# A change to a kernel

A Trainium2 kernel in raw Bass. Each change is traced through the code before it is run; then its result is given, and at the end why.

## The inputs

From the reference program:

~~~python
D_MODEL = 1024
BATCH = 1
SEQ = 256
DEPTH = 2
EPS = 1e-6
ROPE_THETA = 10000.0
MIX_WIDTH = 1024
RET_HEADS = 4
RET_HEAD_DIM = 128
RET_WIDTH = RET_HEADS * RET_HEAD_DIM
RET_CHUNK = 128
HGRN_HEADS = 4
HGRN_DK = 128
HGRN_DV = 128
HGRN_WIDTH = HGRN_HEADS * HGRN_DK
HGRN_CHUNK = 64
AB_IN = 4 * RET_WIDTH + 4 * HGRN_WIDTH
SB_HEADS = 4
SB_HEAD_DIM = 128
SB_WIDTH = SB_HEADS * SB_HEAD_DIM
DIFF_HEADS = 4
DIFF_QK_DIM = 64
DIFF_V_DIM = 128
DIFF_WIDTH = DIFF_HEADS * DIFF_V_DIM
CD_IN = 3 * SB_WIDTH + 3 * DIFF_WIDTH
Q_BLOCK = 128
N_GROUPS = 4
EXPERTS_PER_GROUP = 8
N_EXPERTS = N_GROUPS * EXPERTS_PER_GROUP
TOP_K = 2
EXPERT_FF = 512
ROW_BLOCK = 256
kernel_name = "hybrid_ret_hgrn2_stickbreak_diffattn_hiermoe"
F32 = jnp.float32
~~~

The reference program's inputs, by name, type and shape:

~~~text
x: float32 [1, 256, 1024]
positions: int32 [1, 256]
norm_mix: float32 [2, 1024]
norm_ffn: float32 [2, 1024]
w_in_ab: float32 [1, 1024, 4096]
w_out_ab: float32 [1, 1024, 1024]
ret_gnorm: float32 [1, 4, 128]
hgrn_lb_logits: float32 [3, 512]
hgrn_onorm: float32 [1, 4, 128]
w_in_cd: float32 [1, 1024, 3072]
w_out_cd: float32 [1, 1024, 1024]
diff_qnorm: float32 [1, 64]
diff_knorm: float32 [1, 64]
diff_lam_q1: float32 [1, 64]
diff_lam_k1: float32 [1, 64]
diff_lam_q2: float32 [1, 64]
diff_lam_k2: float32 [1, 64]
diff_subln: float32 [1, 128]
router_group_w: float32 [2, 1024, 4]
router_group_b: float32 [2, 4]
router_expert_w: float32 [2, 1024, 32]
router_expert_b: float32 [2, 32]
w_gate: float32 [2, 32, 1024, 512]
w_up: float32 [2, 32, 1024, 512]
w_down: float32 [2, 32, 512, 1024]
~~~

## The kernel

This version passes the check below. Parts that the changes do not touch are left out, as marked.

~~~python
from contextlib import ExitStack
import math
import numpy as np
import concourse.bass as bass
from concourse import mybir
ALU = mybir.AluOpType
ACT = mybir.ActivationFunctionType
F32 = mybir.dt.float32
I32 = mybir.dt.int32
AX = mybir.AxisListType.X
P = 128
SEQ = 256
D = 1024
LOG_EXP = "natural_log_exp_and_others"
TC = SEQ // P
KC = D // P
HEADS = 4
HD = 128
GROUP_W = HEADS * HD
# ... lines 20 to 23 left out
N_GROUPS = 4
PER_GROUP = 8
N_EXPERTS = N_GROUPS * PER_GROUP
FF = 512
FC = FF // P
TILE = 4
SLOTS = P // TILE
# ... lines 31 to 49 stand in the diff
GROUPS = 6
OVER_BUFFERS = RING // 2
SCRATCH = 1024
BIG = 1e30
LAM_INIT = 0.8 - 0.6 * math.exp(-0.3 * 1)
# ... lines 55 to 60 left out
TRI = 384
# ... lines 62 to 68 left out
ROOTS = ((2, 2), (20, 8), (28, 8), (2, 2), (2, 2), (44, 16), (44, 16), (44, 8), (2, 2))
def shape_constants():
    p = np.arange(P)[:, None]
    f128, f256 = np.arange(P)[None, :], np.arange(SEQ)[None, :]
    parts = {}
    inv = [1.0 / (np.float32(10000.0) ** (np.arange(0, d, 2, dtype=np.float32) / np.float32(d))) for d in (128, 64)]
    parts["gain_cols"] = np.zeros((P, 2 * KC))
# ... lines 76 to 91 stand in the diff
    where, at = {}, 0
    for name, a in parts.items():
        where[name] = (at, at + a.shape[1])
        at += a.shape[1]
    return np.ascontiguousarray(np.concatenate([a.astype(np.float32) for a in parts.values()], 1)), where
# ... lines 97 to 103 left out
def build(nc, t, where, const_width, stop_after=4):
    with ExitStack() as ctx:
        def sb(name, shape, dt=F32):
            return ctx.enter_context(nc.sbuf_tensor(name, shape, dt))
        def sem(name):
            return ctx.enter_context(nc.semaphore(name))
# ... lines 110 to 133 stand in the diff
            a, b = where[name]
            if b <= KEPT_CONSTS:
                return consts[:, a:b]
# ... lines 137 to 143 stand in the diff
        kT = part("mix", 1024, "p (h t) -> p h t", h=HEADS)
        q2T = part("mix", 1024, "p (h t) -> p h t", h=HEADS)
# ... lines 146 to 150 left out
        cumf = part("mix", 1024, "p (h t) -> p h t", h=HEADS)
        tmp = part("mix", 1024)
        st2 = part("mix", HEADS * TRI, "p (h n) -> p h n", h=HEADS)
        by_head = lambda a: a.rearrange("p (h t) -> p h t", h=HEADS)
        h_halves = h[:, :, :, :].rearrange("p a b s -> p a (b s)")
# ... lines 156 to 162 stand in the diff
        h_flat = h[:, :, :, :].rearrange("p a b s -> p (a b s)")
        sta = h_flat[:, 0:HEADS * TRI].rearrange("p (h n) -> p h n", h=HEADS)
        sbe = h_flat[:, HEADS * TRI:(HEADS + 1) * TRI]
        sbz = part("mix1", 2 * TRI, "p (b n) -> p b n", b=2)
        sbl = part("mix1", TRI)
# ... lines 168 to 174 left out
        selw = sb("selw", [P, TC, P])[:, :, :]
        spread = sb("spread", [P, TC, P])[:, :, :]
# ... lines 177 to 183 stand in the diff
        wtab = sb("wtab", [P, TC, N_EXPERTS + TILE])[:, :, :]
        picked = sb("picked", [P, TC, N_EXPERTS])[:, :, :]
        xT = mixed[:, 0, :].rearrange("p (c s) -> p c s", c=KC)
# ... lines 187 to 206 stand in the diff
                 "levels_ready", "scores_done", "st_ready", "pv_done", "sq_out", "out_used",
                 "roped", "turned", "turned_sb", "val_ready", "gate_sig", "gated", "mix_turned", "mixT_ready",
# ... lines 209 to 213 left out
        S = {n: sem(n) for n in names}
        proj_used = [sem(f"proj_used{i}") for i in range(2)]
        unit_landed = [sem(f"unit_landed{i}") for i in range(RING + WIDE)]
        over_landed = {(l, i): sem(f"over{l}_landed{i}") for l in range(2) for i in range(OVER_BUFFERS)}
        MOE_NAMES = ["sel_ready", "gathered", "xT_ready", "sig_ready", "act_ready",
                     "turned", "actT_ready", "y_ready", "y_half", "spread_done", "round_done",
                     "turn", "used", "placed"]
        M = {l: {n: sem(f"moe{l}_{n}") for n in MOE_NAMES} for l in range(2)}
        block = ctx.enter_context(nc.Block())
# ... lines 223 to 230 stand in the diff
            return unit_base(layer) + UNITS_IN[layer] + UNITS_OUT
        def unit_place(layer, n):
# ... lines 233 to 243 left out
        def last_use(layer, place):
            return max(i + 1 for i in range(unit_base(layer), moe_base(layer) + n_moe) if in_turn[i][2] == place)
# ... lines 246 to 252 left out
        def and_wait(eng, instruction, signal, value):
            instruction.then_inc(signal, 1)
            eng.wait_ge(signal, value)
        def proj(g):
            return psum[:, 2 * (g % 2):2 * (g % 2) + 2, :]
        def wait_projected(eng, n):
            eng.wait_ge(S["unit_used"], n if n <= UNITS_IN[0] else unit_base(1) + n - UNITS_IN[0])
        def flat(a):
            return a.rearrange("p a b -> p (a b)")
        def heads(a):
            return a.rearrange("p c (h d) -> p c h d", h=HEADS)
        @block.sync
        def _(sp):
# ... lines 266 to 269 left out
            def load_expert_unit(layer, u):
                quad, matrix, j = u // PER_QUAD, u // TILE % MATRICES, u % TILE
                w, rows = (("w_gate", KC), ("w_up", KC), ("w_down", FC))[matrix]
                if u == n_moe - 1:
                    n = expert_unit(layer, u)
                    sp.wait_ge(S["unit_used"], unit_free(layer, n))
                    for b, signal in enumerate((S["half_landed"], unit_landed[unit_place(layer, n)])):
                        sp.dma_start(slot(layer, n)[:, b * HALF:(b + 1) * HALF],
                                     t["quarters"][layer, 2, j, :, b * HALF:(b + 1) * HALF]).then_inc(signal, 16)
                elif (quad, matrix) in QUARTERED:
                    load_unit(layer, expert_unit(layer, u), lambda s: s, t["quarters"][layer, matrix, j])
                else:
                    src = t[w][layer, quad * TILE + j].rearrange("(p c) n -> p (c n)", c=rows)
                    load_unit(layer, expert_unit(layer, u), lambda s: s, src)
            def group_source(layer, quad, j):
                w, rows = (("w_gate", KC), ("w_up", KC), ("w_down", FC))[j // 2]
                part_ = slice((j % 2) * (rows // 2), (j % 2 + 1) * (rows // 2))
# ... lines 287 to 289 left out
            sp.dma_start(x[:, 0, :], x_in[:, 0, :]).then_inc(S["x_first_landed"], 16)
            sp.dma_start(consts[:, 0:FIRST_CONSTS], t["consts"][:, 0:FIRST_CONSTS]).then_inc(S["first_landed"], 16)
            sp.dma_start(x[:, 1, :], x_in[:, 1, :]).then_inc(S["x_second_landed"], 16)
            def load_in(layer, n):
                load_unit(layer, n, lambda s: s, t["w_in"][layer * UNITS_IN[0] + n])
            for b, signal in enumerate((S["begin_landed"], unit_landed[unit_place(0, 0)])):
# ... lines 296 to 302 stand in the diff
            sp.dma_start(masks0, t["consts"][:, KEPT_CONSTS:LAYER1_CONSTS]).then_inc(S["masks0_landed"], 16)
            for which, name in enumerate(("ret_gnorm", "hgrn_onorm")):
                sp.dma_start(retg[:, which, :], t[name].rearrange("a h d -> a (h d)").broadcast_to([P, GROUP_W])).then_inc(
# ... lines 306 to 333 stand in the diff
                with sp.If(count > SLOTS):
                    sp.wait_ge(S["unit_used"], mb + n_moe)
                    m = M[layer]
                    def over_group(n, quad, j):
                        if not (isinstance(n, int) and n == 0 and j < OVER_BUFFERS):
                            sp.wait_ge(m["used"], n * GROUPS + (j + 1 - OVER_BUFFERS))
                        sp.dma_start(group_buffer(j % OVER_BUFFERS), group_source(layer, quad, j)).then_inc(
# ... lines 341 to 354 left out
            for b in range(2):
                for tc in range(TC):
                    cols = slice(b * 512, (b + 1) * 512)
                    sp.wait_ge(S["finished"], 4 + 2 * b + tc + 1)
                    sp.dma_start(out[:, tc, cols], x[:, tc, cols]).then_inc(S["stored"], 16)
            sp.wait_ge(S["stored"], 16 * 2 * TC)
        ACC, GATE, UP, YB = 0, 4, 5, 6
        def wait_matrices(eng, layer, rnd, i, matrices):
            if isinstance(rnd, int):
                eng.wait_ge(S["unit_used"], i * PER_QUAD + (moe_base(layer) + matrices * TILE))
            else:
                eng.wait_ge(M[layer]["used"], (rnd - 1) * (QUADS * GROUPS) + i * GROUPS + 2 * matrices)
        def keep_busy(pe, times, bank, left, right):
# ... lines 368 to 377 stand in the diff
                               start=False, stop=False, skip_group_check=True)
            return mm
        def moe_pe(pe, layer, over, rnd):
            m = M[layer]
            n17, n16 = rnd * (QUADS + 1), rnd * QUADS
# ... lines 383 to 411 left out
            def matrix(i, matrix, out, inp, rows, width, halfway=lambda: None, quarterway=lambda: None):
# ... lines 413 to 417 left out
                last = (i, matrix) == (QUADS - 1, 2)
                for c in range(rows - per if last else rows):
                    if c == rows // 2:
                        halfway()
                    if c == rows // 4:
# ... lines 423 to 429 stand in the diff
                            if not quartered and c == 0 and n == 0:
                                wait_unit(pe, layer, units[e])
                            slots = slice(e * SLOTS, (e + 1) * SLOTS)
                            unit, at = (units[c // per], (e * per + c % per) * width) if quartered else (units[e], c * width)
# ... lines 434 to 436 left out
                            if not quartered and c == rows - 1 and n == width // 512 - 1:
                                mm.then_inc(S["unit_used"], 1)
                    if quartered and (c + 1) % per == 0:
# ... lines 440 to 446 stand in the diff
            if over:
                gather()
            else:
                gather_chunks(0, 2, YB + 1).then_inc(S["gather_begun"], 1)
# ... lines 451 to 453 left out
            def quad(i, last=False):
                first = not over and i == 0
                if first:
                    pe.wait_ge(S["xT_begun"], layer + 1)
                else:
# ... lines 459 to 467 stand in the diff
                matrix(i, 1, UP, xT, KC, FF)
                pe.wait_ge(m["sel_ready"], n17 + i + 2)
                gather(1 if last else KC // 2)
                pe.wait_ge(m["act_ready"], n16 + i + 1)
# ... lines 472 to 487 left out
            def last_half(n):
                if n == 0:
                    pe.wait_ge(S["half_landed"], 16 * (layer + 1))
                else:
                    wait_unit(pe, layer, expert_unit(layer, n_moe - 1))
                for e in range(TILE):
                    slots = slice(e * SLOTS, (e + 1) * SLOTS)
                    at = n * HALF + e * 512
                    mm = pe.matmul(psum[slots, YB + n, :], actT[:, FC - 1, slots],
                                   slot(layer, expert_unit(layer, n_moe - 1))[:, at:at + 512], start=False, stop=True)
# ... lines 498 to 504 stand in the diff
                last_half(1).then_inc(S["unit_used"], 1)
                with pe.Fori(0, OVER_ROUNDS) as r:
                    moe_pe(pe, layer, 1, r + 1)
                pe.wait_ge(m["y_ready"], 2 * QUADS * OVER_ROUNDS + y_all)
# ... lines 509 to 521 left out
        def moe_act(act, layer, over, rnd):
            m = M[layer]
            n17, n16 = rnd * (QUADS + 1), rnd * QUADS
# ... lines 525 to 534 left out
            def act_quad(i, last=False):
# ... lines 536 to 545 left out
                nc.scalar.copy(y_sb[:, 0:512], psum[:, YB, :]).then_inc(m["y_ready"], 1)
                if last:
                    wait_matrices(act, layer, rnd, i, 3)
                    nc.scalar.copy(y_sb[:, 512:1024], psum[:, YB + 1, :]).then_inc(m["y_ready"], 1)
            keep_gathered(n17 + 1, first=not over)
            with act.Fori(0, QUADS if over else QUADS - 1) as i:
# ... lines 552 to 560 stand in the diff
            STEPS = 1
# ... lines 562 to 583 left out
            def dve_quad(i, last=False):
# ... lines 585 to 596 left out
                if not last:
                    wait_matrices(dve, layer, rnd, i, 3)
                    nc.vector.tensor_copy(y_sb[:, 512:1024], psum[:, YB + 1, :]).then_inc(m["y_ready"], 1)
# ... lines 600 to 603 left out
        def add_experts(dve, layer):
            for n in range(2):
# ... lines 606 to 612 stand in the diff
            roots_asked.append((col, count))
# ... lines 614 to 620 left out
        def take_root(act, turn):
            col, count = ROOTS[len(roots_taken)]
# ... lines 623 to 679 left out
        def by_row(dst, banks):
            return nc.vector.tensor_tensor(dst.rearrange("p (h t) -> p h t", t=SEQ),
                                           flat(banks).rearrange("p (h t) -> p h t", t=SEQ),
                                           inv_row.unsqueeze(1).broadcast_to([P, HEADS, SEQ]), ALU.mult)
# ... lines 684 to 706 left out
        def _(pe):
# ... lines 708 to 776 left out
            def project_out(layer, meanwhile):
                for half in range(2):
# ... lines 779 to 793 left out
                    mm.then_inc(S["unit_used"], 1)
            def route_and_experts(layer):
# ... lines 796 to 804 stand in the diff
                start_sums(pe, layer, (0,))
# ... lines 806 to 813 stand in the diff
                mm = pe.matmul(psum[:, 5, 32:64], ones[:, 0:P], picked[:, 0, :], start=False, stop=True, skip_group_check=True)
# ... lines 815 to 819 left out
            pe.wait_ge(S["filler_ready"], 1)
# ... lines 821 to 834 left out
            def scores_hgrn(hd):
                pe.wait_ge(S["near_ready"], 1)
                bank = next_scores()
                def at(t):
# ... lines 839 to 843 left out
                for width, x_level in reversed(list(zip(LEVELS, levels))):
                    for lo in range(0, SEQ, 2 * width):
                        mid = lo + width
                        cols = at(mid) if width < P else P
# ... lines 848 to 894 left out
            def stick_sums(hd):
                pe.wait_ge(S["stick_l"], hd + 1)
                if hd >= 1:
# ... lines 898 to 906 stand in the diff
                    pe.wait_ge(S["diff_in"], hd)
# ... lines 908 to 929 left out
            def stick_attend():
                pe.wait_ge(S["val_ready"], 4)
                pe.wait_ge(S["stick_a"], HEADS)
                for hd in range(HEADS):
                    cols = slice(hd * HD, (hd + 1) * HD)
                    at = (hd % 2) * SEQ
                    bank = MIX_BANKS[1][1] + hd // 2
                    pe.matmul(psum[:, bank, at:at + SEQ], val[:, 0, cols], sta[:, hd, 0:SEQ], start=True, stop=False,
                              skip_group_check=True)
                    mm = pe.matmul(psum[:, bank, at + P:at + SEQ], val[:, 1, cols], sta[:, hd, SEQ:TRI], start=False, stop=True,
                                   skip_group_check=True)
# ... lines 941 to 965 left out
        def _(act):
# ... lines 967 to 1039 left out
            nc.scalar.activation(tmp, flat(psum[:, 4:6, :]), ACT.Square).then_inc(S["sq_out"], 1)
# ... lines 1041 to 1043 left out
            scaled(flat(qT), 7, ACT.Sigmoid).then_inc(S["gate_sig"], 1)
            finish_mixer(0)
            route(0)
            moe_act(act, 0, 0, 0)
# ... lines 1048 to 1055 stand in the diff
                act.wait_ge(S["turned_sb"], 5)
                nc.scalar.copy(small[0:1, 61:62], small[0:1, 60:61]).then_inc(proj_used[1], 1)
# ... lines 1058 to 1069 left out
            def diff_exp(hd):
                act.wait_ge(S["diff_max"], hd + 1)
                s = dss[:, hd % 2]
                at = 16 * (hd % 2)
# ... lines 1074 to 1079 left out
            def diff_keep(hd):
                act.wait_ge(S["diff_turned"], hd + 1)
                nc.scalar.copy(diff_aT[:, hd, :], psum[:, TURN_BANKS[hd], 0:TRI]).then_inc(S["diff_aT"], 1)
            diff_squares(0)
# ... lines 1084 to 1089 stand in the diff
            diff_exp(1)
            diff_exp(2)
# ... lines 1092 to 1116 left out
        def _(pool):
# ... lines 1118 to 1128 left out
        def _(dve):
            turn = InTurn(dve, S["dve_turn"])
            V = nc.vector
            def finish_mixer(layer):
                dve.wait_ge(S["mix_turned"], 2 * layer + 2)
                keep_mixT(layer, 1, V.tensor_copy).then_inc(S["mixT_ready"], 1)
                for tc in range(TC):
                    if tc == 0:
                        dve.wait_ge(S["out_first"], layer + 1)
                    else:
                        dve.wait_ge(S["unit_used"], moe_base(layer))
                    V.tensor_tensor(x[:, tc, :], x[:, tc, :], flat(psum[:, OUT_BANK[layer] + 2 * tc:OUT_BANK[layer] + 2 * tc + 2, :]),
                                    ALU.add).then_inc(S["added"], 1)
# ... lines 1142 to 1148 stand in the diff
                norm_root(dve, turn, 2 * layer + 1)
            def rope_by_head(src, dst, width, cols, t1, t2):
# ... lines 1151 to 1164 stand in the diff
                inverse_root(dve, V.tensor_scalar(r, r, 1.0 / width, EPS, ALU.mult, ALU.add), turn, col, count)
                return r
# ... lines 1167 to 1273 left out
            turn(V.tensor_tensor(lbw[:, 0, :], lbt[:, 0, :], lb4, ALU.mult))
            turn(V.tensor_scalar(lbw[:, 1, :], lbw[:, 0, :], -1.0, 1.0, ALU.mult, ALU.add))
# ... lines 1276 to 1281 stand in the diff
            wait_projected(dve, 1)
            and_wait(dve, by_row(tmp, proj(0)), S["f_scaled"], 1)
            V.memset(small[:, 4:5], 0.0).then_inc(proj_used[0], 1)
            dve.wait_ge(S["f_sig"], 1)
            for hd in range(HEADS):
                cols = slice(hd * SEQ, (hd + 1) * SEQ)
                V.tensor_scalar(tmp[:, cols], tmp[:, cols], lbw[:, 1, hd:hd + 1], lbw[:, 0, hd:hd + 1], ALU.mult, ALU.add)
                r = V.tensor_scalar(k2T[:, hd, :], cumf[:, hd, :], lbw[:, 1, hd:hd + 1], None, ALU.mult)
            turn(r)
            and_wait(dve, V.tensor_scalar(tmp, tmp, F_FLOOR, None, ALU.max), S["f_ready"], 1)
# ... lines 1292 to 1298 stand in the diff
                            sub[:, :, SUB // 2 - 1].unsqueeze(2).broadcast_to([P, HEADS * NSUB, SUB]),
                            ALU.subtract).then_inc(S["mid_in"], 1)
# ... lines 1301 to 1316 left out
            V.tensor_tensor(flat(near_q), flat(near_q), flat(q2T), ALU.mult).then_inc(S["near_ready"], 1)
# ... lines 1318 to 1321 left out
                r.then_inc(S["levels_ready"], 1)
# ... lines 1323 to 1329 stand in the diff
                dve.wait_ge(S["scores_done"], k + 1)
                V.tensor_tensor(dst, psum[:, 4 + k % 2, 0:TRI], table, ALU.mult).then_inc(S["st_ready"], 1)
            def silu_gate(g, dst):
                dve.wait_ge(S["gate_sig"], g - 5)
                for tc in range(TC):
                    part_ = dst[:, tc * 512:(tc + 1) * 512]
# ... lines 1336 to 1357 left out
            for hd in range(HEADS):
                if hd >= 2:
                    dve.wait_ge(S["pv_done"], hd - 1)
# ... lines 1361 to 1369 stand in the diff
            gated_norm(1, 4, GROUP_W)
# ... lines 1371 to 1374 left out
            moe_dve(dve, 0, 0, 0, gates)
# ... lines 1376 to 1389 stand in the diff
            def stick_in(hd):
# ... lines 1391 to 1404 left out
            def qk_norm_rope(n):
# ... lines 1406 to 1410 left out
                by = lambda a: a.rearrange("p c (h d) -> p c h d", d=64)
                y = tmp1.rearrange("p (c n d) -> p c n d", c=TC, d=64)
                and_wait(dve, V.tensor_tensor(y, by(proj(g)), r.rearrange("p (c n) -> p c n", c=TC).unsqueeze(3)
                                              .broadcast_to([P, TC, 8, 64]), ALU.mult), proj_used[g % 2], 5)
# ... lines 1415 to 1421 stand in the diff
                s = dss[:, hd % 2]
                and_wait(dve, V.scalar_tensor_tensor(s, psum[:, 6:8, 0:TRI], -SCALE_DIFF,
                                                     const("causal_add").unsqueeze(1).broadcast_to([P, 2, TRI]),
                                                     ALU.mult, ALU.subtract), S["diff_in"], hd + 1)
                at = 8 + 16 * (hd % 2)
                V.tensor_reduce(small[:, at:at + 2], s[:, :, 0:P], AX, ALU.min)
                V.tensor_reduce(small[:, at + 2:at + 4], s[:, :, P:TRI], AX, ALU.min).then_inc(S["diff_max"], 1)
            def diff_out(hd):
# ... lines 1430 to 1433 left out
                at = 12 + 16 * (hd % 2)
# ... lines 1435 to 1444 left out
            def diff_norm():
# ... lines 1446 to 1451 left out
                for tc in range(TC):
                    r = V.tensor_tensor(mixed[:, tc, GROUP_W:D].rearrange("p (h d) -> p h d", d=HD),
# ... lines 1454 to 1461 stand in the diff
            diff_in(0)
# ... lines 1463 to 1487 left out
PARAMS = ["x", "norm_ffn", "ret_gnorm", "hgrn_onorm", "w_gate", "w_up", "w_down"]
def laid_out(inputs):
    put = {n: np.ascontiguousarray(inputs[n]) for n in PARAMS}
    w_in, w_out = [], []
    for layer, pair in enumerate(("ab", "cd")):
# ... lines 1493 to 1495 left out
        for half in OUT_ORDER[layer]:
# ... lines 1497 to 1502 left out
    last = slice(N_EXPERTS - TILE, N_EXPERTS)
    put["quarters"] = np.stack([np.stack([quarters(inputs["w_gate"][l, :TILE], KC), quarters(inputs["w_up"][l, last], KC),
                                          quarters(inputs["w_down"][l, last], FC)]) for l in range(2)])
# ... lines 1506 to 1522 stand in the diff
    import concourse.bacc as bacc
    from concourse.bass_utils import run_bass_kernel_spmd
    nc = bacc.Bacc("TRN2", target_bir_lowering=False, num_devices=1, dynamic_dma_scratch_size=SCRATCH)
    consts, where = shape_constants()
# ... lines 1527 to 1532 stand in the diff
    t["out"] = nc.dram_tensor("out", (1, SEQ, D), F32, kind="ExternalOutput").ap()
# ... lines 1534 to 1536 left out
~~~

## The check

Each version is built for the chip and then run in the instruction-level simulator with its race detector on. The run must end, and the outputs must be finite and agree with the reference within bounds. A version can fail by a data race, a semaphore race, a deadlock, NaN or inf, wrong values, a read of memory that it has not written, or a refusal by the build. The simulator fills memory that was never written with NaN and refuses most reads of bytes that still belong to an earlier tile. The race detector takes semaphore waits and drains, with what follows from them, as order. Queue order serves between TensorE's matmuls and transposes, except in the row-tile case below; on another engine it does not order a compute instruction's write after an earlier compute instruction's read, whatever the distance. It also counts as data races, when nothing orders them, two engines on one PSUM bank and 32-partition quadrant, reads included; two matmuls from different row tiles of one tiling mode into one bank and quadrant; and two Pool instructions in which different Q7 cores both read or both write the same 16 partitions, the cores being counted from each operand's start partition. A wait on an engine's compute instruction covers its earlier compute instructions. Most reads of SBUF or PSUM bytes last written under another tensor's name are refused, padding included.

## Change 1, to the kernel above

~~~diff
--- before.py
+++ after.py
@@ -31,19 +31,19 @@
 QUADS = N_EXPERTS // TILE
 OVER_ROUNDS = SEQ // SLOTS - 1
 FIRST_CONSTS = 2 * KC + P + 96
-KEPT_CONSTS = FIRST_CONSTS + 2 * P + SEQ + 32 + N_EXPERTS
+KEPT_CONSTS = FIRST_CONSTS + 2 * P + 32 + N_EXPERTS + 2 * 36
 N_SMALL = 2
-TABLES = (("lbt", (3, HEADS)), ("dg", (2, 64)), ("dlam", (4, 64)), ("subln", (HD,)), ("gcol", (2, KC)), ("rw", (2, KC, 36)),
-          ("rb", (2, 36)))
+TABLES = ((("lbt", (3, HEADS)), ("gcol", (KC,)), ("rw", (KC, 36))),
+          (("dg", (2, 64)), ("dlam", (4, 64)), ("subln", (HD,)), ("gcol", (KC,)), ("rw", (KC, 36))))
 RING = 6
-WIDE = 5
+WIDE = 6
 UNIT = 4096
 HALF = UNIT // 2
 UNITS_IN = (8, 6)
 UNITS_OUT = 2
-PLACES_IN = ((0, 1, 2, 3, 4, 5, 0, 1), (2, 3, 4, 5, 0, 1))
-PLACES_OUT = (2, 3)
-PLACES_MOE = (4, 5, 0, 1, 6, 7, 8, 9, 2, 3, 10)
+PLACES_IN = ((0, 1, 2, 3, 4, 5, 0, 1), (4, 5, 0, 1, 2, 3))
+PLACES_OUT = ((2, 3), (4, 5))
+PLACES_MOE = ((4, 5, 0, 1, 2, 3, 10, 11, 6, 7, 8, 9), (0, 1, 2, 3, 4, 5, 10, 11, 6, 7, 8, 9))
 MATRICES = 3
 PER_QUAD = MATRICES * TILE
 QUARTERED = ((0, 0), (QUADS - 1, 1), (QUADS - 1, 2))
@@ -76,16 +76,17 @@
     parts["ident"] = (p == f128)
     parts["inv_freq"] = np.broadcast_to(np.concatenate(inv)[None, :], (P, 96))
     parts["before"] = (p < f128)
-    parts["from_on"] = (p >= f128)
-    parts["ones"] = np.ones((P, SEQ))
+    parts["ones"] = np.ones((P, P))
     parts["iota"] = np.broadcast_to(np.arange(1, SLOTS + 1)[None, :], (P, SLOTS))
     parts["falling"] = np.broadcast_to((N_EXPERTS - np.arange(N_EXPERTS))[None, :], (P, N_EXPERTS))
+    parts["router_b"] = np.zeros((P, 2 * 36))
     le = np.concatenate([p <= f256, p <= f128], 1)
     lt = np.concatenate([p < f256, p < f128], 1)
     rel = np.concatenate([f256 - p, f128 - p], 1).astype(np.float64)
     parts["decay"] = np.concatenate(
         [np.where(rel >= 0, (1 - 2.0 ** (-5 - h)) ** np.maximum(rel, 0), 0.0) * SCALE for h in range(HEADS)], 1)
     parts["causal_scale"] = le * SCALE
+    parts["from_on"] = (p >= f128)
     parts["strict_add"] = np.where(lt, 0.0, -BIG)
     low = p >= f128
     parts["causal_add"] = np.where(np.concatenate([low, np.ones((P, P), bool), low], 1), 0.0, -BIG)
@@ -110,24 +111,28 @@
         ring = sb("ring", [P, RING, UNIT])
         wide = sb("wide", [P, WIDE * UNIT])
         consts = sb("consts", [P, KEPT_CONSTS])
-        x = sb("x", [P, TC, D])
         h = sb("h", [P, TC, KC, P])
         mixed = sb("mixed", [P, TC, D])
         small = sb("small", [P, 96])
         pos_i = sb("pos_i", [P, TC], I32)
-        rope = sb("rope", [P, 2, TC, 96])
+        rope_kept = sb("rope_kept", [P, 2, TC, 32])
         psum = ctx.enter_context(nc.psum_tensor("psum", [P, 8, 512], F32))
-        arena_w = (WIDE - 1) * UNIT
+        arena_w = (WIDE - 2) * UNIT
+        BORDERS = {"last": arena_w, "final": arena_w + UNIT, "final0": arena_w + UNIT, "final1": arena_w + UNIT}
         taken = {}
         def part(who, width, shape=None, **dims):
             a = taken.get(who, 0)
             taken[who] = a + width
-            assert taken[who] <= (arena_w, UNIT)[who == "last"], (who, taken)
-            a += arena_w * (who == "last")
+            assert taken[who] <= (UNIT if who in BORDERS else arena_w), (who, taken)
+            a += BORDERS.get(who, 0)
             v = wide[:, a:a + width]
             return v.rearrange(shape, **dims) if shape else v
         hT = part("last", KC * SEQ, "p (c t) -> p c t", c=KC)
         gain = part("last", D)
+        x = part("final", TC * D, "p (c d) -> p c d", c=TC)
+        taken["final0"] = taken["final1"] = taken["final"]
+        rope = part("final0", 2 * TC * 96, "p (a c d) -> p a c d", a=2, c=TC)
+        scan_ones = part("final0", SEQ)
         def flat_pair(a):
             return a.rearrange("p a b -> p (a b)")
         def const(name):
@@ -137,7 +142,8 @@
             tables, start = (masks0, KEPT_CONSTS) if b <= LAYER1_CONSTS else (masks1, LAYER1_CONSTS)
             return tables[:, a - start:b - start]
         gain_cols = const("gain_cols").rearrange("p (l c) -> p l c", l=2)
-        ident, before, from_on = const("ident"), const("before"), const("from_on")
+        rb = const("router_b").rearrange("p (l n) -> p l n", l=2)
+        ident, before = const("ident"), const("before")
         ones = const("ones")
         sin_t, cos_t = rope[:, 0], rope[:, 1]
         qT = part("mix", 1024, "p (h t) -> p h t", h=HEADS)
@@ -156,7 +162,7 @@
         levels = [by_head(h_halves[:, 0, :]), by_head(h_halves[:, 1, :])]
         levels += [part("mix", 1024, "p (h t) -> p h t", h=HEADS) for _ in range(2)]
         near_q = part("last", 1024, "p (h t) -> p h t", h=HEADS)
-        LAYER1_CONSTS = where["strict_add"][0]
+        LAYER1_CONSTS = where["from_on"][0]
         masks0 = part("mix", LAYER1_CONSTS - KEPT_CONSTS)
         retg = part("mix", 2 * GROUP_W, "p (a n) -> p a n", a=2)
         taken["mix1"] = keep_mix
@@ -177,7 +183,7 @@
         sig = sb("sig", [P, FF])[:, :]
         y_sb = sb("y_sb", [P, D])[:, :]
         near_k = by_head(y_sb)
-        rt = sb("rt", [P, 512])[:, :]
+        rt = mixed[:, 1, 0:FF]
         diag = sel
         inv_row = flat_pair(selw)
         rank = sb("rank", [P, TC, N_EXPERTS + TILE])[:, :, :]
@@ -187,20 +193,21 @@
         act_h = mixed[:, 1, 0:FF].rearrange("p (c s) -> p c s", c=FC)
         actT = mixed[:, 1, FF:2 * FF].rearrange("p (c s) -> p c s", c=FC)
         lbw = sb("lbw", [P, 4, HEADS])
-        tables = sb("tables", [P, sum(math.prod(shape) for _, shape in TABLES)])
-        def table(wanted, names="abc"):
+        tables = [part(f"final{l}", sum(math.prod(shape) for _, shape in TABLES[l])) for l in range(2)]
+        def table(l, wanted, names="abc"):
             at = 0
-            for name, shape in TABLES:
+            for name, shape in TABLES[l]:
                 if name == wanted:
-                    v = tables[:, at:at + math.prod(shape)]
+                    v = tables[l][:, at:at + math.prod(shape)]
                     if len(shape) == 1:
                         return v
                     dims = " ".join(names[:len(shape)])
                     return v.rearrange(f"p ({dims}) -> p {dims}", **dict(zip(names, shape)))
                 at += math.prod(shape)
-        lbt, dg, dlam, subln, gcol, rw, rb = (table(name) for name, _ in TABLES)
+        lbt, dg, dlam, subln = table(0, "lbt"), table(1, "dg"), table(1, "dlam"), table(1, "subln")
+        gcol, rw = [[table(l, name) for l in range(2)] for name in ("gcol", "rw")]
         over_i = sb("over_i", [P, 2], I32)
-        names = ["small_landed", "begin_landed", "gather_begun", "xT_begun", "half_landed", "x_first_landed", "x_second_landed", "first_landed", "pos_landed", "lb_landed", "masks0_landed", "masks_landed", "consts_landed", "filler_ready", "gain_landed", "gain_used", "unit_used", "stored",
+        names = ["small_landed", "tables_landed", "sums_started", "begin_landed", "gather_begun", "xT_begun", "half_landed", "x_first_landed", "x_second_landed", "first_landed", "pos_landed", "lb_landed", "masks0_landed", "masks_landed", "consts_landed", "filler_ready", "gain_landed", "gain_used", "unit_used", "stored",
                  "act_turn", "dve_turn", "rope_args", "rope_ready", "pos_ready",
                  "squares", "normed", "x_start_turned", "hT_first", "hT_second", "hT_third", "diag_ready", "row_done", "f_scaled", "q_scaled", "lb_in", "lb_exp",
                  "f_sig", "f_ready", "f_log", "cum_ready", "q_sig", "mid_in", "mid_exp", "level_in", "level_exp", "near_ready",
@@ -223,8 +230,8 @@
         n_moe = QUADS * PER_QUAD
         in_turn = []
         for l in range(2):
-            in_turn += [(l, n, p) for n, p in enumerate(PLACES_IN[l] + PLACES_OUT)]
-            in_turn += [(l, UNITS_IN[l] + UNITS_OUT + u, PLACES_MOE[u % len(PLACES_MOE)]) for u in range(n_moe)]
+            in_turn += [(l, n, p) for n, p in enumerate(PLACES_IN[l] + PLACES_OUT[l])]
+            in_turn += [(l, UNITS_IN[l] + UNITS_OUT + u, PLACES_MOE[l][u % (RING + WIDE)]) for u in range(n_moe)]
         def unit_base(layer):
             return layer * (UNITS_IN[0] + UNITS_OUT + n_moe)
         def moe_base(layer):
@@ -296,7 +303,7 @@
                 sp.dma_start(slot(0, 0)[:, b * HALF:(b + 1) * HALF], t["w_in"][0, :, b * HALF:(b + 1) * HALF]).then_inc(signal, 16)
             sp.dma_start(pos_i[:, :], t["positions"]).then_inc(S["pos_landed"], 16)
             sp.dma_start(consts[:, FIRST_CONSTS:], t["consts"][:, FIRST_CONSTS:KEPT_CONSTS]).then_inc(S["consts_landed"], 16)
-            sp.dma_start(tables[:, :], t["tables"]).then_inc(S["lb_landed"], 16)
+            sp.dma_start(tables[0], t["tables0"]).then_inc(S["lb_landed"], 16)
             load_in(0, 1)
             load_in(0, 2)
             load_in(0, 3)
@@ -306,28 +313,36 @@
                     S["small_landed"], 16)
             for layer in range(2):
                 base = unit_base(layer)
-                for n in range(4 if layer == 0 else 0, UNITS_IN[layer]):
+                if layer == 1:
+                    for n in range(4):
+                        load_in(layer, n)
+                    sp.wait_ge(S["unit_used"], last_use(0, RING + WIDE - 1))
+                    sp.dma_start(tables[1], t["tables1"]).then_inc(S["tables_landed"], 16)
+                    sp.wait_ge(S["gain_used"], 1)
+                    sp.wait_ge(S["unit_used"], last_use(0, RING + WIDE - 2))
+                sp.dma_start(gain[:, :], t["norm_ffn"][layer:layer + 1, :].broadcast_to([P, D])).then_inc(S["gain_landed"], 16)
+                for n in range(4, UNITS_IN[layer]):
                     load_in(layer, n)
                 if layer == 1:
                     sp.wait_ge(S["finished"], 2 * TC)
                     sp.dma_start(masks1, t["consts"][:, LAYER1_CONSTS:]).then_inc(S["masks_landed"], 16)
-                if layer == 1:
-                    sp.wait_ge(S["gain_used"], 1)
-                    sp.wait_ge(S["unit_used"], last_use(0, RING + WIDE - 1))
-                sp.dma_start(gain[:, :], t["norm_ffn"][layer:layer + 1, :].broadcast_to([P, D])).then_inc(S["gain_landed"], 16)
                 for n in range(UNITS_OUT):
                     load_unit(layer, UNITS_IN[layer] + n, lambda s: s, t["w_out"][layer * UNITS_OUT + n])
                 mb = moe_base(layer)
-                for u in range(4):
+                for u in range(TILE):
                     load_expert_unit(layer, u)
                 sp.wait_ge(S["gated"], 2 + layer)
                 if layer == 1:
                     sp.wait_ge(S["mix_turned"], 4)
-                for u in range(4, 10):
+                for u in (8, 9, 10, 11, 4, 5):
                     load_expert_unit(layer, u)
                 sp.wait_ge(S["logits_done"], layer + 1)
                 sp.wait_ge(S["normed"], TC * (layer + 1))
-                for u in range(10, n_moe):
+                load_expert_unit(layer, 6)
+                sp.wait_ge(S["sums_started"], layer + 1)
+                sp.wait_ge(S["squares"], TC * (2 * layer + 2))
+                load_expert_unit(layer, 7)
+                for u in range(RING + WIDE, n_moe):
                     load_expert_unit(layer, u)
                 sp.wait_ge(S["route_ready"], layer + 1)
                 count = sp.value_load(over_i[0:1, layer:layer + 1], min_val=0, max_val=SEQ)
@@ -368,10 +383,10 @@
             for _ in range(times):
                 pe.matmul(psum[:, bank, 0:SEQ], left, right, start=True, stop=True, skip_group_check=True)
         def start_sums(pe, layer, banks):
-            pe.wait_ge(M[layer]["y_ready"], 2)
             for b in banks:
-                pe.matmul(psum[:, ACC + b, :], spread[:, 0, :], y_sb[:, 0:512], start=True, stop=False,
-                          skip_group_check=True)
+                mm = pe.matmul(psum[:, ACC + b, :], ident, x[:, b // 2, (b % 2) * 512:(b % 2 + 1) * 512], start=True, stop=False,
+                               skip_group_check=True)
+            return mm
         def spread_back(pe, tc, halves=(0, 1)):
             for n in halves:
                 mm = pe.matmul(psum[:, ACC + 2 * tc + n, :], spread[:, tc, :], y_sb[:, 512 * n:512 * (n + 1)],
@@ -423,7 +438,7 @@
                         quarterway()
                     if quartered and c % per == 0:
                         if last and c > 0:
-                            keep_busy(pe, 3, UP, ident, ones)
+                            keep_busy(pe, 3, UP, ident, consts[:, 0:SEQ])
                         wait_unit(pe, layer, units[c // per])
                     for n in range(width // 512):
                         for e in range(TILE):
@@ -440,7 +455,7 @@
                         mm.then_inc(S["unit_used"], 1)
             pe.wait_ge(m["sel_ready"], n17 + 1)
             if over:
-                pe.wait_ge(m["y_ready"], 2 * (n16 + 1))
+                pe.wait_ge(m["y_ready"], 2 * n16)
             else:
                 pe.wait_ge(S["normed"], TC * (layer + 1))
             count = None
@@ -459,9 +474,10 @@
                     pe.wait_ge(m["xT_ready"], (n17 + i) * 2 + 1)
                 matrix(i, 0, GATE, xT, KC, FF, halfway=lambda: pe.wait_ge(m["xT_ready"], (n17 + i) * 2 + 2),
                        quarterway=gather_rest if first else lambda: None)
-                pe.wait_ge(m["y_ready"], 2 * (n16 + i + 1))
-                for tc in range(TC):
-                    spread_back(pe, tc)
+                if not first:
+                    pe.wait_ge(m["y_ready"], 2 * (n16 + i))
+                    for tc in range(TC):
+                        spread_back(pe, tc)
                 if not last:
                     up_and_down(i)
             def up_and_down(i, last=False):
@@ -498,7 +514,7 @@
                 return mm
             def spread_half(n, tc):
                 spread_back(pe, tc, (n,)).then_inc(m["spread_done"], 1)
-            y_all = 2 * (QUADS + 1)
+            y_all = 2 * QUADS
             with pe.If(count > SLOTS):
                 up_and_down(QUADS - 1, last=True)
                 last_half(0).then_inc(m["y_half"], 1)
@@ -552,9 +568,6 @@
                 act_quad(i)
             if not over:
                 act_quad(QUADS - 1, last=True)
-        def clear_outputs(layer):
-            nc.vector.memset(y_sb, 0.0).then_inc(M[layer]["y_ready"], 1)
-            nc.vector.memset(flat(spread), 0.0).then_inc(M[layer]["y_ready"], 1)
         def moe_dve(dve, layer, over, rnd, after_one_hots=None):
             m = M[layer]
             n17, n16 = rnd * (QUADS + 1), rnd * QUADS
@@ -606,7 +619,7 @@
                 for tc in range(TC):
                     part_ = x[:, tc, 512 * n:512 * (n + 1)]
                     dve.wait_ge(M[layer]["spread_done"], 2 * n + tc + 1)
-                    nc.vector.tensor_tensor(part_, part_, psum[:, ACC + 2 * tc + n, :], ALU.add).then_inc(S["finished"], 1)
+                    nc.vector.tensor_copy(part_, psum[:, ACC + 2 * tc + n, :]).then_inc(S["finished"], 1)
         roots_asked, roots_taken = [], []
         def inverse_root(dve, instruction, turn, col, count):
             assert ROOTS[len(roots_asked)] == (col, count)
@@ -796,9 +809,9 @@
                 def logits(tc):
                     for c in range(KC):
                         mm = pe.matmul(psum[:, 4, tc * 36:(tc + 1) * 36], hT[:, c, tc * P:(tc + 1) * P],
-                                       rw[:, layer, c, :], start=c == 0, stop=c == KC - 1)
+                                       rw[layer][:, c, :], start=c == 0, stop=c == KC - 1)
                     return mm
-                pe.wait_ge(S["router_ready"], 2)
+                pe.wait_ge(S["router_ready"], layer + 1)
                 pe.wait_ge(S["xT_first"], layer + 1)
                 logits(0)
                 turn_x(pe, layer, 1)
@@ -806,8 +819,8 @@
                 pe.wait_ge(S["xT_second"], layer + 1)
                 pe.wait_ge(S["xT_third"], layer + 1)
                 logits(1).then_inc(S["logits_done"], 1)
-                start_sums(pe, layer, (1, 2, 3))
-                keep_busy(pe, 5, 7, ident, ones)
+                start_sums(pe, layer, (1, 2, 3)).then_inc(S["sums_started"], 1)
+                keep_busy(pe, 5, 7, ident, consts[:, 0:SEQ])
                 pe.wait_ge(S["picked_ready"], layer + 1)
                 both = picked.rearrange("p c e -> p (c e)")
                 pe.matmul(psum[:, 5, 0:64], before, both, start=True, stop=False, skip_group_check=True)
@@ -898,9 +911,9 @@
                     pe.wait_ge(S["stick_arg"], hd)
                 else:
                     pe.wait_ge(S["diff_aT"], 2)
-                pe.matmul(psum[:, 5, 0:SEQ], from_on, sbl[:, 0:SEQ], start=True, stop=False, skip_group_check=True)
+                pe.matmul(psum[:, 5, 0:SEQ], const("from_on"), sbl[:, 0:SEQ], start=True, stop=False, skip_group_check=True)
                 pe.matmul(psum[:, 5, P:SEQ], ones[:, 0:P], sbl[:, SEQ:TRI], start=False, stop=True, skip_group_check=True)
-                mm = pe.matmul(psum[:, 5, SEQ:TRI], from_on, sbl[:, SEQ:TRI], start=True, stop=True, skip_group_check=True)
+                mm = pe.matmul(psum[:, 5, SEQ:TRI], const("from_on"), sbl[:, SEQ:TRI], start=True, stop=True, skip_group_check=True)
                 mm.then_inc(S["stick_r"], 1)
             def diff_scores(hd):
                 if hd >= 1:
@@ -1048,8 +1061,6 @@
             take_over_rounds(0)
             nc.scalar.preload_act_table_set(LOG_EXP)
             begin_act(act, turn, 1)
-            act.wait_ge(S["lam_dot"], 1)
-            nc.scalar.activation(small[:, 40:42], small[:, 40:42], ACT.Exp).then_inc(S["lam_exp"], 1)
             def keep_keys():
                 wait_projected(act, 12)
                 nc.scalar.copy(flat(kT), flat(proj(11))).then_inc(S["turned_sb"], 1)
@@ -1084,6 +1095,8 @@
             take_root(act, turn)
             diff_squares(1)
             keep_turned(q2T, 3)
+            act.wait_ge(S["lam_dot"], 1)
+            nc.scalar.activation(small[:, 40:42], small[:, 40:42], ACT.Exp).then_inc(S["lam_exp"], 1)
             take_root(act, turn)
             keep_turned(k2T, 4)
             diff_exp(0)
@@ -1142,7 +1155,6 @@
                     if tc == 0:
                         V.memset(wtab.rearrange("p c e -> p (c e)"), 0.0)
                         V.memset(rank.rearrange("p c e -> p (c e)"), 0.0)
-                        clear_outputs(layer)
                 dve.wait_ge(S["added"], 2 * layer + 2)
                 dve.wait_ge(S["x_turned"], TC * layer + 2)
                 keep_xT(layer, 1, slice(1, 2), V.tensor_copy).then_inc(S["xT_third"], 1)
@@ -1151,14 +1163,16 @@
                 half = width // 2
                 n = GROUP_W // width
                 x1, x2 = src[:, :, :, 0:half], src[:, :, :, half:width]
-                for_all = lambda tab: tab[:, :, cols].unsqueeze(2).broadcast_to([P, TC, n, half])
-                c, s = for_all(cos_t), for_all(sin_t)
+                for_all = lambda tab: tab.unsqueeze(2).broadcast_to([P, TC, n, half])
+                c, s = for_all(cols[:, 1]), for_all(cols[:, 0])
                 turn(V.tensor_tensor(t1, x1, c, ALU.mult))
                 turn(V.tensor_tensor(t2, x2, s, ALU.mult))
                 turn(V.tensor_tensor(dst[:, :, :, 0:half], t1, t2, ALU.subtract))
                 turn(V.tensor_tensor(t1, x2, c, ALU.mult))
                 turn(V.tensor_tensor(t2, x1, s, ALU.mult))
                 return V.tensor_tensor(dst[:, :, :, half:width], t1, t2, ALU.add)
+            def gain_router(l):
+                V.tensor_tensor(rw[l], rw[l], gcol[l].unsqueeze(2).broadcast_to([P, KC, 36]), ALU.mult).then_inc(S["router_ready"], 1)
             def inverse_rms(squares, col, count, width):
                 r = small[:, col:col + count]
                 turn(V.tensor_reduce(r, squares, AX, ALU.add))
@@ -1276,6 +1290,8 @@
             dve.wait_ge(S["rope_ready"], 1)
             turn(V.tensor_tensor(cos_t, cos_t, cos_t, ALU.mult))
             turn(V.tensor_scalar(cos_t, cos_t, -2.0, 1.0, ALU.mult, ALU.add))
+            turn(V.memset(scan_ones, 1.0))
+            turn(V.tensor_copy(rope_kept[:, :, :, :], rope[:, :, :, 64:96]))
             by_ret = rope[:, :, :, 0:64]
             turn(V.tensor_tensor(by_ret, by_ret, small[:, 2:4].unsqueeze(1).unsqueeze(3).broadcast_to([P, 2, TC, 64]), ALU.mult))
             keep_row(dve, turn, 0)
@@ -1292,7 +1308,7 @@
             dve.wait_ge(S["f_log"], 1)
             dve.wait_ge(S["consts_landed"], 16)
             for hd in range(HEADS):
-                r = V.tensor_tensor_scan(cumf[:, hd, :], ones, tmp[:, hd * SEQ:(hd + 1) * SEQ], 0.0, ALU.mult, ALU.add)
+                r = V.tensor_tensor_scan(cumf[:, hd, :], scan_ones, tmp[:, hd * SEQ:(hd + 1) * SEQ], 0.0, ALU.mult, ALU.add)
             and_wait(dve, r, S["cum_ready"], 1)
             sub = flat(cumf).rearrange("p (i s) -> p i s", s=SUB)
             V.tensor_tensor(tmp.rearrange("p (i s) -> p i s", s=SUB), sub,
@@ -1323,7 +1339,7 @@
             def rope_ret(g, col):
                 wait_projected(dve, g + 1)
                 t12 = tmp.rearrange("p (a c h d) -> p a c h d", a=2, c=TC, h=HEADS)
-                and_wait(dve, rope_by_head(heads(proj(g)), heads(mixed[:, :, col:col + GROUP_W]), HD, slice(0, 64),
+                and_wait(dve, rope_by_head(heads(proj(g)), heads(mixed[:, :, col:col + GROUP_W]), HD, rope[:, :, :, 0:64],
                                            t12[:, 0], t12[:, 1]), S["roped"], g - 1)
                 V.memset(small[:, 4:5], 0.0).then_inc(proj_used[g % 2], 1)
             def mask(k, dst, table):
@@ -1361,9 +1377,7 @@
                 mask(3 + hd, st[:, hd % 2, :], decay(hd))
             mask(7, st2[:, 3, :], const("causal_scale"))
             dve.wait_ge(S["small_landed"], 16 * N_SMALL)
-            for l in range(2):
-                V.tensor_tensor(rw[:, l], rw[:, l], gcol[:, l, :].unsqueeze(2).broadcast_to([P, KC, 36]),
-                                ALU.mult).then_inc(S["router_ready"], 1)
+            gain_router(0)
             gated_norm(0, 6, 0)
             silu_gate(6, flat(kT))
             gate_it(0, kT, 0)
@@ -1376,14 +1390,7 @@
             take_over_rounds(0)
             add_experts(dve, 0)
             begin_dve(dve, turn, 1)
-            for i in range(2):
-                turn(V.tensor_tensor(dlam[:, 2 * i, :], dlam[:, 2 * i, :], dlam[:, 2 * i + 1, :], ALU.mult))
-                r = V.tensor_reduce(small[:, 40 + i:41 + i], dlam[:, 2 * i, :], AX, ALU.add)
-            and_wait(dve, r, S["lam_dot"], 1)
-            dve.wait_ge(S["lam_exp"], 1)
             neg_lam = small[:, 42:43]
-            turn(V.tensor_tensor(neg_lam, small[:, 41:42], small[:, 40:41], ALU.subtract))
-            turn(V.tensor_scalar(neg_lam, neg_lam, -LAM_INIT, None, ALU.add))
             key_scale = small[:, 38:40]
             turn(V.tensor_scalar(key_scale, small[:, 2:4], SCALE, None, ALU.mult))
             keep_row(dve, turn, 1)
@@ -1415,7 +1422,7 @@
                 turn(V.tensor_tensor(tmp1.rearrange("p (n d) -> p n d", d=64), tmp1.rearrange("p (n d) -> p n d", d=64),
                                      dg[:, n, :].unsqueeze(1).broadcast_to([P, 16, 64]), ALU.mult))
                 t12 = tmp2.rearrange("p (a c h d) -> p a c h d", a=2, c=TC, d=32)
-                and_wait(dve, rope_by_head(y, by(mixed[:, :, n * GROUP_W:(n + 1) * GROUP_W]), 64, slice(64, 96),
+                and_wait(dve, rope_by_head(y, by(mixed[:, :, n * GROUP_W:(n + 1) * GROUP_W]), 64, rope_kept,
                                            t12[:, 0], t12[:, 1]), S["roped"], 3 + n)
             def diff_in(hd):
                 dve.wait_ge(S["scores_done"], 8 + hd + 1)
@@ -1454,8 +1461,17 @@
                                         mixed[:, tc, GROUP_W:D].rearrange("p (h d) -> p h d", d=HD),
                                         subln[:, :].unsqueeze(1).broadcast_to([P, HEADS, HD]), ALU.mult)
                 r.then_inc(S["gated"], 1)
+            dve.wait_ge(S["tables_landed"], 16)
             qk_norm_rope(0)
+            for i in range(2):
+                turn(V.tensor_tensor(dlam[:, 2 * i, :], dlam[:, 2 * i, :], dlam[:, 2 * i + 1, :], ALU.mult))
+                r = V.tensor_reduce(small[:, 40 + i:41 + i], dlam[:, 2 * i, :], AX, ALU.add)
+            r.then_inc(S["lam_dot"], 1)
+            gain_router(1)
             qk_norm_rope(1)
+            dve.wait_ge(S["lam_exp"], 1)
+            turn(V.tensor_tensor(neg_lam, small[:, 41:42], small[:, 40:41], ALU.subtract))
+            turn(V.tensor_scalar(neg_lam, neg_lam, -LAM_INIT, None, ALU.add))
             wait_projected(dve, 11)
             and_wait(dve, by_row(flat(qT), proj(10)), proj_used[0], 6)
             dve.wait_ge(S["masks_landed"], 16)
@@ -1506,17 +1522,17 @@
     final = put["quarters"][:, 2, 3].reshape(2, P, TILE, 2, 512)
     put["quarters"][:, 2, 3] = final.transpose(0, 1, 3, 2, 4).reshape(2, P, UNIT)
     every = lambda a: np.broadcast_to(a.reshape(1, -1), (P, a.size))
-    by_row = lambda a: a.reshape(2, KC, P, -1).transpose(2, 0, 1, 3).reshape(P, -1)
-    tables = {
-        "lbt": inputs["hgrn_lb_logits"].reshape(3, HEADS, P).transpose(2, 0, 1).reshape(P, -1),
-        "dg": np.concatenate([every(inputs["diff_qnorm"]), every(inputs["diff_knorm"])], 1),
-        "dlam": np.concatenate([every(inputs["diff_lam_" + n]) for n in ("q1", "k1", "q2", "k2")], 1),
-        "subln": every(inputs["diff_subln"]),
-        "gcol": by_row(inputs["norm_ffn"]),
-        "rw": by_row(np.concatenate([inputs["router_group_w"], inputs["router_expert_w"]], 2)),
-        "rb": every(np.concatenate([inputs["router_group_b"], inputs["router_expert_b"]], 1)),
-    }
-    put["tables"] = np.concatenate([tables[name] for name, _ in TABLES], 1)
+    by_row = lambda a: a.reshape(KC, P, -1).transpose(1, 0, 2).reshape(P, -1)
+    for l in range(2):
+        tables = {
+            "lbt": inputs["hgrn_lb_logits"].reshape(3, HEADS, P).transpose(2, 0, 1).reshape(P, -1),
+            "dg": np.concatenate([every(inputs["diff_qnorm"]), every(inputs["diff_knorm"])], 1),
+            "dlam": np.concatenate([every(inputs["diff_lam_" + n]) for n in ("q1", "k1", "q2", "k2")], 1),
+            "subln": every(inputs["diff_subln"]),
+            "gcol": by_row(inputs["norm_ffn"][l]),
+            "rw": by_row(np.concatenate([inputs["router_group_w"][l], inputs["router_expert_w"][l]], 1)),
+        }
+        put[f"tables{l}"] = np.concatenate([tables[name] for name, _ in TABLES[l]], 1)
     put["positions"] = inputs["positions"].reshape(TC, P).T
     return {f"in_{n}": np.ascontiguousarray(a) for n, a in put.items()}
 def kernel(**inputs):
@@ -1527,6 +1543,8 @@
     arrays = laid_out(inputs)
     a, b = where["gain_cols"]
     consts[:, a:b] = inputs["norm_mix"].reshape(2, KC, P).transpose(2, 0, 1).reshape(P, 2 * KC)
+    a, b = where["router_b"]
+    consts[:, a:b] = np.concatenate([inputs["router_group_b"], inputs["router_expert_b"]], 1).reshape(1, -1)
     arrays["in_consts"] = consts
     t = {n[3:]: nc.dram_tensor(n, a.shape, mybir.dt.from_np(a.dtype), kind="ExternalInput").ap()
          for n, a in arrays.items()}
~~~

### Trace

1. Hunks in order.
- Constants: `WIDE` 5 to 6, `KEPT_CONSTS`, per-layer `TABLES`, new place lists.
- `shape_constants`: `ones` is 128 wide, `from_on` moves behind `causal_scale`, `router_b` is added.
- Buffers: `x`, `rope`, `scan_ones` and both tables go to "final" in `wide`; `rope_kept` is added; `rt` becomes `mixed[:, 1, 0:FF]`.
- Semaphores: `tables_landed`, `sums_started`.
- SP: the loads are reordered, with units 6 and 7 late.
- PE: `start_sums` uses `ident` and `x`; the first `spread_back` goes; `y_ready` counts drop by 2; `keep_busy` reads `consts[:, 0:SEQ]`.
- `clear_outputs` goes; `add_experts` copies.
- Router gain is per layer; `dlam`/`lam_exp` move later; rope tables are passed as views.
- Host arrays are split per layer.

2. Space. Before: ring 98304 B, wide 81920, consts 816·4=3264, x 8192, rope 1536, rt 2048, tables 1188·4=4752, in all 200016 B. After: ring 98304, wide 98304, consts 632·4=2528, `rope_kept` 512, in all 199648 B. The rest is unchanged, so the total falls by 368 B. Semaphores grow by two names and one `unit_landed`; the visible lists stay under the 256 on the core, of which some are reserved.

3. Does "final" fit one unit of 4096? `x` takes 2048. "final0" adds 384+256+308=948, giving 2996. "final1" adds 128+256+128+8+288=808, giving 2856. "last" keeps 2048+1024+1024=4096. Both asserts hold. `arena_w` stays 4·4096. In "mix1", `masks1` grows by the 128 columns of `from_on`; the other sizes are left out, so that total cannot be formed.

4. Constants. FIRST is 16+128+96=240. KEPT is 240+128+128+32+32+72=632, exactly the end of `router_b`. `masks0` holds decay 1536 plus `causal_scale` 384 and ends at `from_on`. `consts[:, 0:SEQ]` spans 16 columns of the second DMA, which the old `ones` needed too; its products go to filler banks. PE reads `from_on` after `stick_l`; DVE passes `wait_ge(S["masks_landed"], 16)` before the stick work that leads there.

5. Places. `x` starts at arena_w+UNIT, which is place 11. Unit u=7 lands there in both layers, so the expert weights overwrite the residual. Is that a loss? `start_sums` puts `x[:, b//2, (b%2)*512:...]` through `ident` into ACC bank b with `start=True`. Later `spread_back` adds, and `tensor_copy` brings bank `2*tc+n` back to `x[:, tc, 512n:]`. The indices match, b=2·tc+n. The residual is carried once, so the copy rightly replaces the add.

6. Is every reader of `x` finished before unit 7 lands? SP waits `logits_done`, `normed` 2(layer+1), `sums_started` layer+1, `squares` 4 then 8. `sums_started` sits on bank 3's matmul, after banks 0 to 2 and `turn_x` on PE, and the Trainium skill (TensorE page) states that matmuls complete in program order. In layer 0, `rw[0]` is covered by `logits_done`; rope and `scan_ones` were read by DVE long before `picked`/`added`. The bodies that increment `squares` and `normed` are left out; two per norm and two norms per layer give 4 and 8.

7. Does `start_sums` read `x` after the mixer add, having lost its `y_ready` wait? It follows `turn_x(pe, layer, 1)`, which must read `x[:, 1]` and so follow both adds. In layer 1 the DVE reads of the projection banks belong to those same adds, so writing bank 0 is ordered too; in layer 0 PE's wait on `xT_first` orders it.

8. Writing `x` back: the last user of place 11 in layer 0 is u=91 (91 mod 12 = 7), an up unit of quad 7. DVE waits `spread_done`, later on PE. Overflow rounds load ring buffers only. Places 10 and 11 are outside the ring, and `x` is not needed until the copy.

9. Other places. Layer 0 loads in-units at 4,5,0,1 last, out-units at 2,3, u0..3 at 4,5,0,1, u4,5 at 2,3. Units 8 to 11 go to the arena after `gated`; u6 takes place 10 after `logits_done` and `normed`, freeing `hT` and `gain`. Layer 1: in 4,5,0,1,2,3, out 4,5, u0..3 at 0..3, u4,5 at 4,5. Each waits only on an earlier use. Unit 12 reuses unit 0's place, and u=95 takes place 9. PE consumes gate units 0 to 3 first, so the late unit 7 closes no cycle.

10. SP in layer 1 loads four units, waits for u=91's and u=90's uses and `gain_used` 1, then loads the last two. Could `gain_used` need in-units 4 or 5? Its increment is left out; the count 1 and its guarding of layer 0's gain place it at layer 0's norm. `tables1` lands above `x`, columns 2048 to 2855, disjoint from the DVE copy.

11. `y_ready` counts. The two memset increments are gone. Quad 0 yields 2, so quad i waits 2(n16+i). At i=1 that is 2; at i=7, 14; the end waits `2*QUADS`=16. The over round rnd=1 waits 16 in the gather and at i=0, where the last quad's result is spread. `first` excludes over, so that spread is kept. All counts shift by the removed 2.

12. Do `y_sb` and `spread` still need the memsets? The first `spread_back` comes at quad 1, after a full `y_sb` from banks 6 and 7. The code that fills `spread` is left out; its shape is that of transposed `selw`, whole tiles. The layer 1 write of `y_sb` by ACT follows PE work behind layer 0's `spread_done`.

13. `rt` over `mixed[:, 1, 0:FF]`: DVE passes `wait_ge(S["mix_turned"], 2*layer+2)` in `finish_mixer` before routing, so the mixer values have been read. `act_h` later overwrites the same bytes. DVE queue order does not order that write after `gates`' reads of `rt`. The write follows PE's gate and up matrices, and PE waits `sel_ready` n17+1, a DVE increment at or after the one-hots. Whether the last read of `rt` precedes such an increment, or carries a `turn`, is in left-out lines. This stays the open risk.

14. Tables. DVE waits `tables_landed` 16 before `dg`, `dlam`, `rw[1]`, `subln`. `gain_router(0)` and `(1)` give `router_ready` 1 and 2, and PE waits layer+1. `rw[layer][:, c, :]` is [P, 36]. `gcol` [P, 8] unsqueezes correctly. The host concatenates in `TABLES[l]` order with matching widths.

15. Lambda. DVE: rope 0, `lam_dot`, rope 1, wait `lam_exp`. ACT: root, `diff_squares(1)`, `keep_turned(q2T, 3)`, wait `lam_dot`, Exp, root. `keep_turned` needs only rope 0, which precedes `lam_dot`; rope 1's root follows the Exp. No cycle. The wait on the second reduce covers the first. Columns 40 to 42 miss the roots at 28..35 and 44 on, and `key_scale` at 38..39.

16. Rope. `cols[:, 1]` is cosine and `cols[:, 0]` sine, [P, TC, half], broadcast over heads. `rope_kept` is copied after `turn` on the cosine, before unit 7 destroys `rope`. The scan reads `scan_ones` [P, 256], set under `turn`.

17. Weighing: no printed line gives a fault. The riskiest new access is unit 7's DMA over `x`, closed by `sp.wait_ge(S["sums_started"], layer + 1)` with the `squares` and `normed` waits. What remains is the `rt`/`act_h` overlap and the unseen "mix1" total, neither shown to fail. The forecast is a pass, with a data race as the next likeliest result.

Verdict before the run: it passes the check (chance of passing: 77 in 100).

### Result

The version passed the check. It also gave the right result on a Trainium2 chip.

## Why change 1 passed

A near version failed with a data race:

~~~text
RaceCondition: Single-core race (core 0)
READ(wide) without proper synchronization with prior op WRITE(wide) that updates tables_landed to 16, but this READ only waited on tables_landed >= 0. The prior op is SDMA packets on HWDGE queue of SP (qSPDynamicHW) engines 0,1,2,3,4,5,6,7,8,9,10,11,12,13,14,15 (#122 on engine 0).
Prior Instruction I-397 :  SP DMACopy wait:S[unit_used]>=102 out=[dt.float32@wide_set+22528:[[24576, 128], [1, 808]]] in=[dt.float32@in_tables1_set:[[808, 128], [1, 808]]] queue=qSPDynamicHW mode=Copy oob_is_err=True cce_op=AluOpType.bypass single_packet=False ant_dge_precooked=True  update:S[tables_landed]+=16
[cut]
~~~

From that version to this one:

~~~diff
--- before.py
+++ after.py
@@ -1462,6 +1462,6 @@
                                         subln[:, :].unsqueeze(1).broadcast_to([P, HEADS, HD]), ALU.mult)
                 r.then_inc(S["gated"], 1)
+            dve.wait_ge(S["tables_landed"], 16)
             qk_norm_rope(0)
-            dve.wait_ge(S["tables_landed"], 16)
             for i in range(2):
                 turn(V.tensor_tensor(dlam[:, 2 * i, :], dlam[:, 2 * i, :], dlam[:, 2 * i + 1, :], ALU.mult))
~~~

Layer 1's `dg`, `dlam`, `subln`, `gcol` and `rw` no longer arrive with the early constants. SP writes them late, by `sp.dma_start(tables[1], t["tables1"])`, into the "final1" part of `wide`, where an expert unit lay before. The first reader is `qk_norm_rope(0)`, whose multiply takes `dg[:, n, :]`. The line that keeps it right is `dve.wait_ge(S["tables_landed"], 16)`, placed ahead of that call.

The near version had the same wait one line lower, after `qk_norm_rope(0)`. Its message says a read of `wide` "only waited on tables_landed >= 0", against the DMA from `in_tables1`. That DMA starts at element 22528 = 20480 + 2048 with width 808, which is "final1" after `x`. Its `S[unit_used]>=102` is the use of unit 91: 10 units precede the experts, and 10 + 91 + 1 = 102. The part of the message that names the reader is cut. The lines that differ leave likely the `dg` multiply inside `qk_norm_rope(0)`, since the later readers had the wait.

The deciding rule comes from the message and the stated check: a read of DMA-written bytes must be ordered after that DMA by semaphore waits or drains, with what follows from them; here that is the wait on the DMA's own semaphore. The Trainium skill's DMA page agrees that only the full 16 means the data has landed. The passing version is shown right in the simulator and, separately, on the chip; no chip run of the near version is shown.

The trace in hindsight. The forecast was right. Step 14 closed the risk that the near run exposes: "DVE waits `tables_landed` 16 before `dg`". Step 17 ranked unit 7's load over `x` as riskiest; its closing waits also stand. Recounted: 200016 and 199648 bytes, fills 2996 and 2856, last user of place 11 u=91, `y_ready` 14 and 16. 

Steps 6, 7, 8, 10, 12 and 15 rested partly on left-out lines: the `squares` and `normed` bodies, `OUT_BANK`, the overflow buffers, `gain_used`, the fill of `spread`, and `keep_turned`. The pass settles, for the run made, the doubts of step 13 over `rt` and `act_h`, of step 3 over the "mix1" total, and of step 10 over a cycle.

To carry over. When a table's load is moved late and into reused bytes under its own semaphore, find the first reader, inside helper functions too, and check that the wait for the full DMA count of 16 stands before that call, not merely before the later readers.
